# A change to a kernel

A Trainium2 kernel in raw Bass for eight cores. Each change is traced through the code before it is run; then its result is given, and at the end why.

## The inputs

From the reference program:

~~~python
D_MODEL = 1024
BATCH = 1
SEQ = 512
DEPTH = 2
N_EVEN = (DEPTH + 1) // 2
N_ODD = DEPTH // 2
D_FF = 2816
MIX_WIDTH = D_MODEL
ATTN_WIDTH = MIX_WIDTH // 2
DIFF_HEADS = 4
DIFF_HEAD_DIM = ATTN_WIDTH // (2 * DIFF_HEADS)
DIFF_V_DIM = 2 * DIFF_HEAD_DIM
POOL_WIDTH = MIX_WIDTH - ATTN_WIDTH
POOL_GROUPS = 4
POOL_GROUP_DIM = POOL_WIDTH // POOL_GROUPS
POOL_WINDOWS = (2, 4, 8, 16)
EVEN_IN = 3 * ATTN_WIDTH + POOL_WIDTH
CONV_WIDTH = 3
CONV_DIM = D_MODEL
Q_BLOCK = 128
EPS = 1e-6
kernel_name = "hybrid_diffattn_pool_shortconv_macaron"
_drawn_inputs = setup_inputs
def setup_inputs(seed: int = 0) -> dict:
    key = jax.random.key(seed)
    ks = iter(jax.random.split(key, 32))
    f32 = jnp.float32
    def nrm(shape, fan_in):
        return jax.random.normal(next(ks), shape, f32) * (fan_in ** -0.5)
    def gain(shape):
        return jnp.ones(shape, f32) + 0.05 * jax.random.normal(next(ks), shape, f32)
    return {
        "x": jax.random.normal(next(ks), (BATCH, SEQ, D_MODEL), f32),
        "ffn1_norm": gain((DEPTH, D_MODEL)),
        "ffn1_w_gate": nrm((DEPTH, D_MODEL, D_FF), D_MODEL),
        "ffn1_w_up": nrm((DEPTH, D_MODEL, D_FF), D_MODEL),
        "ffn1_w_down": nrm((DEPTH, D_FF, D_MODEL), D_FF),
        "ffn2_norm": gain((DEPTH, D_MODEL)),
        "ffn2_w_gate": nrm((DEPTH, D_MODEL, D_FF), D_MODEL),
        "ffn2_w_up": nrm((DEPTH, D_MODEL, D_FF), D_MODEL),
        "ffn2_w_down": nrm((DEPTH, D_FF, D_MODEL), D_FF),
        "mix_norm": gain((DEPTH, D_MODEL)),
        "even_w_in": nrm((N_EVEN, D_MODEL, EVEN_IN), D_MODEL),
        "even_w_out": nrm((N_EVEN, MIX_WIDTH, D_MODEL), MIX_WIDTH),
        "q_gain": gain((N_EVEN, DIFF_HEAD_DIM)),
        "k_gain": gain((N_EVEN, DIFF_HEAD_DIM)),
        "subln_gain": gain((N_EVEN, DIFF_V_DIM)),
        "lambda_q1": 0.1 * jax.random.normal(next(ks), (N_EVEN, DIFF_HEAD_DIM), f32),
        "lambda_k1": 0.1 * jax.random.normal(next(ks), (N_EVEN, DIFF_HEAD_DIM), f32),
        "lambda_q2": 0.1 * jax.random.normal(next(ks), (N_EVEN, DIFF_HEAD_DIM), f32),
        "lambda_k2": 0.1 * jax.random.normal(next(ks), (N_EVEN, DIFF_HEAD_DIM), f32),
        "w_pool": nrm((N_EVEN, POOL_GROUPS, POOL_GROUP_DIM, POOL_GROUP_DIM), POOL_GROUP_DIM),
        "pool_scale": gain((N_EVEN, POOL_WIDTH)),
        "odd_w_in": nrm((N_ODD, D_MODEL, 3 * CONV_DIM), D_MODEL),
        "conv_w": nrm((N_ODD, CONV_WIDTH, CONV_DIM), CONV_WIDTH),
        "odd_w_out": nrm((N_ODD, CONV_DIM, D_MODEL), CONV_DIM),
    }
def setup_inputs(seed=0):
    import zlib
    import numpy as np
    out = dict(_drawn_inputs(seed))
    spreads = {}
    factors = {'lambda_k2': 3.644}
    for name, (base, spread) in spreads.items():
        noise = np.random.default_rng([zlib.crc32(name.encode()), seed]).standard_normal(out[name].shape)
        drawn = base * np.exp(spread * noise) if base else spread * noise
        out[name] = __import__('jax').numpy.asarray(drawn.astype(out[name].dtype))
    for name, factor in factors.items():
        out[name] = (out[name] * factor).astype(out[name].dtype)
    return out
~~~

## The kernel

This version passes the check below. Parts that the changes do not touch are left out, as marked.

~~~python
from contextlib import ExitStack
import numpy as np
from concourse import mybir
F32 = mybir.dt.float32
F32R = mybir.dt.float32r
ALU = mybir.AluOpType
ACT = mybir.ActivationFunctionType
AX_X = mybir.AxisListType.X
CORES = 8
P = 128
D = 1024
T = 512
FF = 2816
NB = D // P
TB = T // P
FT = FF // P
GROUPS = (4, 3, 3, 3, 3, 3, 3)
# ... lines 18 to 21 left out
EPS = 1e-6
X_BLOCKS = (0, 1, 2, 4, 6, 8)
LAM_INIT = 0.8 - 0.6
MASKED = -1e30
OWN = T // CORES
ROWS = OWN + CONV - 1
POOL_ROWS = ROWS + max(WINDOWS) - 1
UNIT = 8 * P
CHUNK = 512
HALVES = D // CHUNK
HALF_NB = NB // 2
CHUNKS = [(c, min(CHUNK, FF - c)) for c in range(0, FF, CHUNK)]
RAW = 20
GX_SLOTS = 8
X_SLOTS = 2
EXTRA = GX_SLOTS + X_SLOTS
SPLIT = 4
MORE_SPLIT = 3
# ... lines 40 to 46 stand in the diff
U_K = FFN_UNITS
U_Q = U_K + 4
U_V = U_Q + 4
U_U = U_V + 4
U_EVEN_OUT = U_U + 4
U_FFN = [U_EVEN_OUT + 8, U_EVEN_OUT + 8 + FFN_UNITS]
U_ODD = U_FFN[1] + FFN_UNITS
U_ODD_OUT = U_ODD + 24
U_FFN.append(U_ODD_OUT + 8)
ODD_ORDER = (("c", 0), ("h", 0), ("c", 1), ("h", 1), ("b", 0), ("b", 1))
ODD_END = {which: U_ODD + 4 * (i + 1) for i, which in enumerate(ODD_ORDER)}
ODD_END["c", 0] += 2
UNITS = U_FFN[2] + FFN_UNITS
FFN_GU = 2 * NB * FF // UNIT
FFN_DOWN = FFN_UNITS - FFN_GU
FIRST_EXTRA = U_U + RAW
BEFORE_X = 10
FIRST_MORE = U_EVEN_OUT + 4
# ... lines 65 to 71 stand in the diff
COL_QGAIN = COL_PSCALE + HEADS
COL_KGAIN, COL_SUB, N_COLS = COL_QGAIN + 1, COL_QGAIN + 2, COL_QGAIN + 3
TURN_NORM = (2, 3, 4, 5)
FIRST_TILES = 2
FIRST_KS = ((0, 1), (2, 3), (4, 5), (6, 7))
WARM = 14
GATE_BANKS = (0, 2)
DOWN_BANKS = (4, 5, 6, 7)
SPREAD_BANK = 7
SUMS_AT, SPREAD_AT = 0, NB - 2
KV_BANK, Q_BANK, STAT_BANK, U_BANK = 0, 4, 5, 7
X_OWN_BANK = 6
KT_BANKS = (6, 7)
QT_BANK = 4
SCORE_BANK = 4
POOL_BANK = 7
WT_BANKS = (6, 6, 3, 3)
# ... lines 89 to 92 left out
RES_BANKS = (6, 7)
# ... lines 94 to 96 left out
def tile_bank(t):
    return (*GATE_BANKS, DOWN_BANKS[0])[t] if t <= FIRST_TILES else GATE_BANKS[(t - FIRST_TILES - 1) % 2]
# ... lines 99 to 104 left out
def stream_plan():
# ... lines 106 to 108 left out
    def rows(name, layer, k, nk, col, width=CHUNK):
        units.append([(name, layer, k + j, col, width) for j in range(nk)])
    def chunk(name, layer, col, width=CHUNK, ks=(0, NB)):
        nk = UNIT // width
        for k in range(ks[0], ks[1], nk):
            rows(name, layer, k, nk, col, width)
    def ffn(which, layer):
        gate, up, down = (f"{which}_w_{kind}" for kind in ("gate", "up", "down"))
        for ks in ((0, HALF_NB), (HALF_NB, NB)):
            chunk(gate, layer, 0, CHUNK, ks)
            chunk(up, layer, 0, CHUNK, ks)
        for col, width in CHUNKS[1:]:
            chunk(gate, layer, col, width)
            chunk(up, layer, col, width)
        for n in range(HALVES):
            chunk(down, layer, n * CHUNK, CHUNK, (0, FT))
    def out_projection(name, order):
        for ks in order:
            for n in range(HALVES):
                chunk(name, 0, n * CHUNK, CHUNK, ks)
    for q, n in enumerate(GROUPS):
        first = sum(GROUPS[:q])
        if q == 0:
            for ks in FIRST_KS:
                units.append([(f"ffn1_w_{kind}", 0, k, t * P, P)
                              for k in ks for t in range(FIRST_TILES) for kind in ("gate", "up")])
# ... lines 135 to 138 left out
        for i in range(0, len(tiles), UNIT // P):
            units.append(tiles[i:i + UNIT // P])
    for col in (1, 0, 2, 3):
        chunk("even_w_in", 0, col * CHUNK)
    for n, k in EVEN_OUT:
        rows("even_w_out", 0, k, 2, n * CHUNK)
    ffn("ffn2", 0)
    ffn("ffn1", 1)
    for which, half in ODD_ORDER:
        col = "bch".index(which) * D + half * CHUNK
        if (which, half) == ("c", 0):
            for ks in ((0, HALF_NB), (HALF_NB, NB)):
                chunk("odd_w_in", 0, col, CHUNK, ks)
                chunk("odd_w_in", 0, col + D, CHUNK, ks)
        elif (which, half) != ("h", 0):
# ... lines 154 to 157 left out
def raw_slots():
    slots, uses, before = [], [], []
    last, count = {}, {}
    oldest = [u % RAW for u in sorted(range(FIRST_EXTRA, FIRST_EXTRA + RAW), key=lambda u: u + 3 * (u - RAW in WHOLE))]
# ... lines 162 to 165 left out
    for u in range(UNITS):
# ... lines 167 to 173 left out
def split_slots():
    slots, before, counts, last = [], [], [], {}
    count, first = 0, None
    for u in range(UNITS):
        if u in WHOLE:
            slots.append(None)
            before.append(None)
        else:
            if u < FIRST_MORE:
                slot = count % SPLIT
            else:
                first = count if first is None else first
                at = (count - first) % (SPLIT + MORE_SPLIT)
# ... lines 187 to 193 left out
def build(nc, x_in, stream, params, w_pool, lambdas, mask_in, windows_in, ident_in, pairs_in, halo_in, out):
    raw_slot, raw_use, slot_before = raw_slots()
    split_slot, split_before, split_count = split_slots()
    with ExitStack() as ctx:
# ... lines 198 to 221 left out
        with nc.sbuf_tensor("hs", [P, FT, 2, ROWS], F32R) as hs:
            pass
        with nc.sbuf_tensor("hs_pairs", [P, FT, 2, OWN], F32R) as hs_pairs:
            pass
        with nc.sbuf_tensor("kT", [P, HEADS, T], F32) as kT:
# ... lines 227 to 232 left out
        with nc.sbuf_tensor("gs_pairs", [P, NB, 2, OWN], F32R) as gs_pairs:
            pass
        with nc.sbuf_tensor("wT", [P, HEADS, TB, ROWS], F32) as wT:
            pass
        gs = sb("gs", [P, NB, 2, ROWS], F32R)
        with nc.sbuf_tensor("pool_w", [P, HEADS, P], F32) as pool_w:
            pass
        ys = sb("ys", [P, NB, 2, ROWS], F32R)
        g32 = sb("g32", [P, NB, ROWS])
        x_tok = sb("x_tok", [ROWS, D])
# ... lines 243 to 245 left out
        act_tok = sb("act_tok", [P, 2, CHUNK])
        hid_tok = sb("hid_tok", [P, 2, CHUNK])
        square_tok = sb("square_tok", [P, 2, CHUNK])
# ... lines 249 to 272 left out
        ps = ctx.enter_context(nc.psum_tensor("ps", [P, 8, T], F32))
# ... lines 274 to 295 left out
        (tok_new, tok_squared, tok_norm, xT_ps, g32_new, ghi_done, gs_ready, tok_silu,
         hid_new, hidT_ps, hs_hi, hs_ready, c_taken, z_new, b_taken, zT_ps, bT_ps, z_taken, conv_new, conv_hi,
         conv_ready, factor_ps, factor_ready, pair_gate, pair_up, pair_ps, pair_silu, pair_new, pair_hi,
         pair_ready, pair_low, step, pool_step) = (sem(n) for n in (
             "tok_new tok_squared tok_norm xT_ps g32_new ghi_done gs_ready tok_silu "
             "hid_new hidT_ps hs_hi hs_ready c_taken z_new b_taken zT_ps bT_ps z_taken conv_new conv_hi "
             "conv_ready factor_ps factor_ready pair_gate pair_up pair_ps pair_silu pair_new pair_hi "
             "pair_ready pair_low step pool_step").split())
        def raw_unit(u):
            slot = raw_slot[u]
            return raw[:, slot, :] if slot < RAW else raw_more[:, slot - RAW, :]
# ... lines 307 to 311 left out
        def splittable(u, used):
            return u < UNITS and (split_before[u] is None or split_before[u] < used)
        def down_last(q, m):
            i = down_order(GROUPS[q]).index((m, GROUPS[q] - 1))
            return U_DOWN[q] + i // (UNIT // P), i % (UNIT // P) == UNIT // P - 1
# ... lines 317 to 319 left out
        def hidden_count(f, c):
            return len(CHUNKS) * f + c + 1
        def up_end(f, c):
            return U_FFN[f] + sum(2 * NB * width // UNIT for _, width in CHUNKS[:c + 1])
        def gate_end(f, c):
            return up_end(f, c) - (NB * CHUNKS[c][1] // UNIT if c else HALF_NB * CHUNK // UNIT)
        def turn_end(s, n):
            if s in (0, 3):
                return (U_EVEN_OUT, U_ODD_OUT)[s // 3] + 6 + 2 * n
            return U_FFN[{1: 0, 2: 1, 4: 2}[s]] + FFN_GU + (n + 1) * FFN_DOWN // HALVES
# ... lines 330 to 335 left out
        def _(sp):
            def load(u):
                if slot_before[u] in WHOLE:
                    sp.wait_ge(w_used, slot_before[u] + 1)
                elif slot_before[u] is not None:
# ... lines 341 to 345 left out
                sp.dma_start(raw_unit(u), stream[u]).then_inc(raw_in[raw_slot[u]], 16)
# ... lines 347 to 349 left out
            sp.dma_start(raw_unit(0)[:, 0:CHUNK], stream[0, :, 0:CHUNK]).then_inc(first_half, 16)
            sp.dma_start(raw_unit(0)[:, CHUNK:], stream[0, :, CHUNK:]).then_inc(raw_in[raw_slot[0]], 16)
# ... lines 352 to 355 left out
            for dst, src in ((lam_rows[:, :, :], lambdas), (ident[:, :], ident_in), (mask, mask_in),
                             (windows, windows_in), (pool_w[:, :, :], w_pool), (halo[:, :], halo_in),
                             (pairs[:, :], pairs_in[:, 0:OWN]), (repeat[:, :], pairs_in[0:OWN, OWN:])):
                sp.dma_start(dst, src).then_inc(consts_in, 16)
            for u in range(4, UNITS):
                load(u)
            for n in range(HALVES):
                sp.wait_ge(tok_new, 2 * 4 + n + 1)
                sp.dma_start(out[:, n * CHUNK:(n + 1) * CHUNK],
                             x_tok[0:OWN, n * CHUNK:(n + 1) * CHUNK]).then_inc(stored, 16)
# ... lines 366 to 368 left out
        def _(pool):
# ... lines 370 to 372 left out
            for r in range(2):
# ... lines 374 to 378 left out
                for m in range(NB):
                    pool.wait_ge(sq_done, NB * r + m + 1)
                    pool.tensor_tensor(acc[:, :], acc[:, :], squares[:, m % 2, :],
                                       ALU.add).then_inc(sq_added, 1)
                    pool.wait_ge(sq_added, NB * r + m + 1)
            steps = [0]
            def then(instruction):
                steps[0] += 1
                instruction.then_inc(pool_step, 1)
                pool.wait_ge(pool_step, steps[0])
            def inverse_root(r, mean, total, count, power):
                then(pool.tensor_scalar(mean, total, 1.0 / count, EPS, ALU.mult, ALU.add))
# ... lines 391 to 393 left out
            for i in range(TB + 1):
                rows = P if i < TB else ROWS
                pool.wait_ge(qk_summed, i + 1)
                inverse_root(qk_rs[0:rows, i, :], qk_ms[0:rows, i, :], qk_ss[0:rows, i, :], HD,
                             minus_half[0:rows, :]).then_inc(qk_factors, 1)
            for i in range(HEADS // PAIR_HEADS):
                own = slice(i * PAIR_HEADS, (i + 1) * PAIR_HEADS)
                pool.wait_ge(o_summed, i + 1)
                inverse_root(o_rs[:, own], o_ms[:, own], o_ss[:, own], P,
                             minus_half[0:ROWS, 0:PAIR_HEADS]).then_inc(o_factors, 1)
            for s in range(len(TURN_NORM)):
                pool.wait_ge(tok_squared, 2 * s + 2)
                then(pool.tensor_tensor(ms1[:, :], ss[:, 0:1], ss[:, 1:2], ALU.add))
                inverse_root(R2[:, :], ms1[:, :], ms1[:, :], D, minus_half[0:ROWS, 0:1]).then_inc(tok_norm, 1)
        @block.tensor
        def _(pe):
            def wait_unit(u):
                if u in WHOLE:
# ... lines 412 to 419 stand in the diff
                pe.matmul(dst, hi, moving_lo, start=False, stop=False)
                return pe.matmul(dst, lo, moving_hi, start=False, stop=end)
            def row_product(dst, tokens_hi, tokens_lo, u, i, width, begin, end):
                hi, lo = (w[:, i * width:(i + 1) * width] for w in split_unit(u))
# ... lines 424 to 442 stand in the diff
                return u
            def row_units(bank, tokens, u, ks, n_k, width=CHUNK, rows=ROWS, first_k=0, last_k=None):
                per_unit = UNIT // width
                last_k = n_k - 1 if last_k is None else last_k
                for j, k in enumerate(range(*ks)):
                    if j % per_unit == 0:
# ... lines 449 to 455 stand in the diff
                    if j % per_unit == per_unit - 1:
                        done.then_inc(w_used, 1)
                        u += 1
                return u
            def square_sums(bank, signal):
                for tb in range(TB):
                    done = pe.matmul(ps[:, bank, tb:tb + 1], acc[:, tb * P:(tb + 1) * P], ones[:, 0:1],
                                     start=True, stop=True)
                done.then_inc(signal, 1)
            def first_tiles():
                banks = [tile_bank(t) + kind for t in range(FIRST_TILES) for kind in range(2)]
                hi, lo = split_unit(0)
                pe.wait_ge(hi_first, 1)
                pe.wait_ge(xhi_done, 1)
                for i, bank in enumerate(banks):
                    pe.matmul(ps[:, bank, :], hi[:, i * P:(i + 1) * P], gx[:, 0, 0, :], start=True, stop=False)
                pe.wait_ge(gx_ready, 1)
                for i, bank in enumerate(banks):
                    pe.matmul(ps[:, bank, :], hi[:, i * P:(i + 1) * P], gx[:, 0, 1, :], start=False, stop=False)
                pe.wait_ge(lo_first, 1)
                for i, bank in enumerate(banks):
                    pe.matmul(ps[:, bank, :], lo[:, i * P:(i + 1) * P], gx[:, 0, 0, :], start=False, stop=False)
                for u, ks in enumerate(FIRST_KS):
                    wait_unit(u)
                    for k in ks[u == 0:]:
                        pe.wait_ge(gx_ready, k + 1)
                        for i, bank in enumerate(banks):
                            done = tile_product(ps[:, bank, :], u, k % 2 * len(banks) + i,
# ... lines 484 to 503 left out
            def down(q, u0):
                tiles, per_unit = GROUPS[q], UNIT // P
                if q == 0:
                    pe.wait_ge(up_scaled, FIRST_TILES + 1)
                for i, (m, k) in enumerate(down_order(tiles)):
# ... lines 509 to 511 left out
                    if i % per_unit == 0:
                        wait_unit(u0 + i // per_unit)
                    if m == 0:
                        pe.wait_ge(h_ready, sum(GROUPS[:q]) + k + 1)
                    done = tile_product(ps[:, DOWN_BANKS[tile % len(DOWN_BANKS)], :], u0 + i // per_unit, i % per_unit,
                                        h[:, k, 0, :], h[:, k, 1, :], k == 0, k == tiles - 1)
                    if i % per_unit == per_unit - 1:
# ... lines 519 to 525 left out
            for q, tiles in enumerate(GROUPS):
# ... lines 527 to 529 left out
                down(q, U_DOWN[q])
            def all_tokens(u0, j):
                wait_unit(u0 + j)
                ks = (2 * j, 2 * j + 1)
                if j < NB // 2 - 1:
                    order = [(k, tb) for k in ks for tb in range(TB)]
                else:
                    order = [(k, tb) for tb in range(TB) for k in ks]
                pe.wait_ge(gx_ready, NB + ks[1] + 1)
                for k, tb in order:
                    own = slice(tb * P, (tb + 1) * P)
                    done = row_product(ps[:, KV_BANK + tb, :], gx[:, k, 0, own], gx[:, k, 1, own],
                                       u0 + j, k - ks[0], CHUNK, k == 0, k == NB - 1)
# ... lines 543 to 545 left out
            pe.wait_ge(up_scaled, FT)
# ... lines 547 to 608 left out
            row_units(U_BANK, gx_own, U_U, (0, NB), NB, rows=POOL_ROWS)
# ... lines 610 to 620 left out
            for g in range(HEADS):
                done = pe.matmul(ps[:, POOL_BANK, g * ROWS:(g + 1) * ROWS], pool_w[:, g, :], g32[:, g, :],
# ... lines 623 to 625 left out
            def transpose_tokens(s, n):
                pe.wait_ge(tok_new, 2 * s + n + 1)
                for j in range(HALF_NB):
                    at = n * CHUNK + j * P
                    done = pe.transpose(ps[:, TURN_BANKS[n], j * ROWS:(j + 1) * ROWS], x_tok[:, at:at + P],
                                        ident[0:ROWS, 0:ROWS])
                done.then_inc(xT_ps, 1)
            def first_chunks(s, u, banks, units=row_units, gs=gs):
                pe.wait_ge(g32_new if u in WHOLE else gs_ready, 2 * s + 1)
# ... lines 635 to 640 left out
                pe.wait_ge(g32_new if u in WHOLE else gs_ready, 2 * s + 2)
# ... lines 642 to 644 left out
                if s == 3:
                    pe.wait_ge(tok_norm, s + 1)
                    pe.matmul(ps[:, FACTOR_BANK, 0:1], repeat[:, :], R2[0:OWN, 0:1], start=True,
                              stop=True).then_inc(factor_ps, 1)
                return units(banks[1], gs, u, (HALF_NB, NB), NB)
            def transpose_hidden(f, c):
# ... lines 651 to 654 left out
                for j in range(CHUNKS[c][1] // P):
# ... lines 656 to 658 left out
            def ffn(f, s):
                u = first_chunks(s, U_FFN[f], (0, 1))
                for c in range(1, len(CHUNKS)):
                    if c >= 2:
                        pe.wait_ge(hid_new, hidden_count(f, c - 2))
                    width = CHUNKS[c][1]
                    u = row_units(GATE_BANKS[c % 2], gs, u, (0, NB), NB, width)
                    transpose_hidden(f, c - 1)
                    u = row_units(GATE_BANKS[c % 2] + 1, gs, u, (0, NB), NB, width)
                last = len(CHUNKS) - 1
                pe.wait_ge(hs_ready, hidden_count(f, last - 2))
                u = row_units(RES_BANKS[0], hs, u, (0, 8), FT)
                transpose_hidden(f, last)
                pe.wait_ge(hs_ready, hidden_count(f, last - 1))
                u = row_units(RES_BANKS[0], hs, u, (8, 4 * last), FT)
                pe.wait_ge(hs_ready, hidden_count(f, last))
                u = row_units(RES_BANKS[0], hs, u, (4 * last, FT), FT)
                u = row_units(RES_BANKS[1], hs, u, (0, 6), FT)
                transpose_tokens(s + 1, 0)
                row_units(RES_BANKS[1], hs, u, (6, FT), FT)
            def add_pairs(c):
                pe.wait_ge(pair_up, c + 1)
                pe.wait_ge(pair_gate, c + 1)
                if c >= 2:
                    pe.wait_ge(pair_new, c - 1)
                for kind, src in enumerate((act_tok, hid_tok)):
                    for j in range(CHUNKS[c][1] // P):
                        at = kind * CHUNK // 2 + j * OWN
                        done = pe.matmul(ps[:, TURN_BANKS[c % 2], at:at + OWN], src[:, c % 2, j * P:(j + 1) * P],
                                         pairs[:, :], start=True, stop=True)
                done.then_inc(pair_ps, 1)
            def last_ffn(s):
                u = first_chunks(s, U_FFN[2], (0, 1), pair_units, gs_pairs)
                for c in range(1, len(CHUNKS)):
                    if c >= 2:
# ... lines 694 to 700 stand in the diff
                last = len(CHUNKS) - 1
                for c in range(last):
                    pe.wait_ge(pair_ready, c + 1)
                    u = pair_units(RES_BANKS[0], hs_pairs, u, (4 * c, 4 * c + 4), FT)
                    if c == 1:
# ... lines 706 to 712 stand in the diff
                    done = pe.transpose(ps[:, OT_BANKS[i], hd * ROWS:(hd + 1) * ROWS],
                                        act_tok[0:ROWS, 0, hd * P:(hd + 1) * P], ident[0:ROWS, 0:ROWS])
                done.then_inc(oT_ps, 1)
            for i, (n, k) in enumerate(EVEN_OUT):
                if i == 0:
                    pe.wait_ge(pool_scaled, 1)
                if i == 2:
                    transpose_weights(3)
                if U_EVEN_OUT + i not in WHOLE:
                    pe.wait_ge(pool_ready, 1)
                if i == 3:
                    transpose_heads(0)
                    weigh_values(3)
                    pe.wait_ge(y_ready, 1)
                if i == 5:
                    transpose_heads(1)
# ... lines 729 to 731 left out
                row_units(RES_BANKS[n], ys, U_EVEN_OUT + i, (k, k + 2), NB, first_k=HALF_NB, last_k=HALF_NB - 1)
            ffn(0, 0)
            ffn(1, 1)
            def transpose_conv(half, bank, src, ready, done_sem):
                pe.wait_ge(ready, half + 1)
                for j in range(HALF_NB):
                    done = pe.transpose(ps[:, bank, j * ROWS:(j + 1) * ROWS],
                                        src[0:ROWS, half, j * P:(j + 1) * P], ident[0:ROWS, 0:ROWS])
# ... lines 740 to 751 left out
            transpose_conv(0, BT_BANK, square_tok, b_taken, bT_ps)
            u = row_units(ODD_BANKS[1][2], gs, u, (middle, NB), NB)
            pe.wait_ge(conv_ready, 1)
            u = row_units(RES_BANKS[0], ys, u, (0, HALF_NB), NB)
            transpose_conv(1, BT_BANK, square_tok, b_taken, bT_ps)
            u = row_units(RES_BANKS[1], ys, u, (0, HALF_NB), NB)
            pe.wait_ge(conv_ready, 2)
            u = row_units(RES_BANKS[0], ys, u, (HALF_NB, NB), NB)
            u = row_units(RES_BANKS[1], ys, u, (HALF_NB, NB - 2), NB)
            transpose_tokens(3, 0)
            row_units(RES_BANKS[1], ys, u, (NB - 2, NB), NB)
            last_ffn(3)
        @block.scalar
        def _(act):
            rounded = [0]
            def ahead(used, before=UNITS):
                while rounded[0] < before and splittable(rounded[0], used):
                    u = rounded[0]
                    rounded[0] += 1
                    if u in WHOLE:
                        continue
                    act.wait_ge(raw_in[raw_slot[u]], 16 * (raw_use[u] + 1))
                    if split_before[u] is not None:
                        act.wait_ge(w_used, split_before[u] + 1)
                    act.activation(split_unit(u)[0], raw_unit(u), ACT.Copy).then_inc(hi_done, 1)
# ... lines 777 to 791 left out
            act.activation(split_unit(0)[0][:, 0:CHUNK], raw_unit(0)[:, 0:CHUNK], ACT.Copy).then_inc(hi_first, 1)
# ... lines 793 to 795 left out
            act.activation(split_unit(0)[0][:, CHUNK:], raw_unit(0)[:, CHUNK:], ACT.Copy).then_inc(hi_done, 1)
# ... lines 797 to 878 left out
            def take_heads(i):
                part = slice(i * PAIR_HEADS * P, (i + 1) * PAIR_HEADS * P)
                act.wait_ge(o_ps, (i + 1) * PAIR_HEADS)
                act.activation(act_tok[0:ROWS, 0, part], ps[0:ROWS, O_BANKS[i], part], ACT.Copy)
                act.activation(square_tok[0:ROWS, 0, part], ps[0:ROWS, O_BANKS[i], part],
# ... lines 884 to 912 left out
            act.activation(g32[:, 0:HEADS, :],
# ... lines 914 to 918 left out
            act.activation(ys[:, HEADS:NB, 0, :], g32[:, HEADS:NB, :], ACT.Copy).then_inc(pool_hi, 1)
# ... lines 920 to 926 left out
            def square_half(s, n):
                act.wait_ge(tok_new, 2 * s + n + 1)
                act.activation(square_tok[0:ROWS, n, :], x_tok[:, n * CHUNK:(n + 1) * CHUNK], ACT.Square,
                               accum_out=ss[:, n:n + 1]).then_inc(tok_squared, 1)
            def round_half(s, n):
                act.wait_ge(g32_new, 2 * s + n + 1)
                blocks = slice(n * HALF_NB, (n + 1) * HALF_NB)
                dst, rows = (gs_pairs, OWN) if s == 3 else (gs, ROWS)
                act.activation(dst[:, blocks, 0, :], g32[:, blocks, 0:rows], ACT.Copy).then_inc(ghi_done, 1)
            def turn(s, transposed, next_u):
                ahead(turn_end(s, 0) - LAG)
                square_half(s, 0)
                ahead(transposed - LAG)
                round_half(s, 0)
                ahead(turn_end(s, 1) - LAG)
# ... lines 942 to 945 left out
            def take_hidden(f, c):
                act.wait_ge(hidT_ps, hidden_count(f, c))
                tiles = CHUNKS[c][1] // P
# ... lines 949 to 951 left out
            def ffn(f, s):
                for c, (_, width) in enumerate(CHUNKS):
                    ahead(gate_end(f, c) - LAG)
# ... lines 955 to 958 left out
                    act.activation(act_tok[0:ROWS, c % 2, 0:width], ps[0:ROWS, GATE_BANKS[c % 2], 0:width],
# ... lines 960 to 962 left out
                    ahead(up_end(f, c) - LAG)
                ahead(U_FFN[f] + FFN_GU + 4 - LAG)
                take_hidden(f, len(CHUNKS) - 1)
            def by_channel(kind, c):
                return ps[:, TURN_BANKS[c % 2], kind * CHUNK // 2:kind * CHUNK // 2 + CHUNKS[c][1] // 2]
            def last_ffn():
                def silu(c):
                    act.wait_ge(pair_ps, c + 1)
                    if c >= 2:
                        act.wait_ge(pair_new, c - 1)
                    act.activation(square_tok[:, 0, c % 2 * CHUNK // 2:c % 2 * CHUNK // 2 + CHUNKS[c][1] // 2],
                                   by_channel(0, c), ACT.Silu).then_inc(pair_silu, 1)
                def round_pairs(c):
                    tiles = CHUNKS[c][1] // P
                    act.wait_ge(pair_new, c + 1)
                    act.activation(hs_pairs[:, 4 * c:4 * c + tiles, 0, :],
                                   square_tok[:, 1, c % 2 * CHUNK // 2:c % 2 * CHUNK // 2 + CHUNKS[c][1] // 2]
                                   .rearrange("p (a n) -> p a n", n=OWN), ACT.Copy).then_inc(pair_hi, 1)
# ... lines 981 to 987 stand in the diff
                            act.wait_ge(factor_ready, 1)
                        act.wait_ge(w_used, end)
                        if c >= 2:
                            act.wait_ge(pair_ps, c - 1)
                        act.activation(dst[:, c % 2, 0:width], ps[:, GATE_BANKS[c % 2] + kind, 0:width],
# ... lines 993 to 1007 stand in the diff
                                   scale=0.5).then_inc(pair_low, 1)
            turn(0, U_EVEN_OUT + 7, U_FFN[0])
            ffn(0, 0)
            turn(1, U_FFN[0] + FFN_GU + FFN_DOWN // HALVES + 3, U_FFN[1])
            ffn(1, 1)
            turn(2, U_FFN[1] + FFN_GU + FFN_DOWN // HALVES + 3, U_ODD)
            def round_conv(half):
                act.wait_ge(conv_new, half + 1)
                act.activation(ys[:, half * HALF_NB:(half + 1) * HALF_NB, 0, 0:OWN],
                               g32[:, half * HALF_NB:(half + 1) * HALF_NB, 0:OWN], ACT.Copy).then_inc(conv_hi, 1)
            def take_c(half, end):
                ahead(end - LAG)
                act.wait_ge(w_used, end)
                act.wait_ge(tok_norm, 3)
                act.activation(act_tok[0:ROWS, half, :], ps[0:ROWS, ODD_BANKS[half][0], :], ACT.Copy,
                               scale=R2[:, 0:1]).then_inc(c_taken, 1)
            def take_b(half, end):
                ahead(end - LAG)
                act.wait_ge(w_used, end)
                act.activation(square_tok[0:ROWS, half, :], ps[0:ROWS, ODD_BANKS[half][2], :], ACT.Copy,
                               scale=R2[:, 0:1]).then_inc(b_taken, 1)
            def take_z(half):
                zT = ps[:, ZT_BANK, 0:HALF_NB * ROWS].rearrange("p (k n) -> p k n", n=ROWS)
                act.wait_ge(zT_ps, half + 1)
                act.activation(zb[:, half, :, CONV - 1:], zT[:, :, 0:OWN], ACT.Copy)
                act.activation(zb[:, half, :, 0:CONV - 1], zT[:, :, OWN:ROWS], ACT.Copy,
# ... lines 1034 to 1046 left out
            turn(3, U_ODD_OUT + 7, U_FFN[2])
            last_ffn()
        @block.vector
        def _(dve):
            steps = [0]
            def then(instruction):
                steps[0] += 1
                instruction.then_inc(step, 1)
                dve.wait_ge(step, steps[0])
            rest = [0]
            def ahead(used, before=UNITS):
                while rest[0] < before and splittable(rest[0], used):
                    rest_of_unit()
            def rest_of_unit():
                u = rest[0]
                rest[0] += 1
                if u not in WHOLE:
                    hi, lo = split_unit(u)
                    dve.wait_ge(hi_done, split_count[u])
                    dve.tensor_tensor(lo, raw_unit(u), hi, ALU.subtract).then_inc(lo_done, 1)
            def lead(end):
                ahead(end - LAG, end + LEAD)
            def rest_of_gx(r, m):
                dve.wait_ge(xhi_done, NB * r + m + 1)
                dve.scalar_tensor_tensor(gx[:, m, 1, :], x[:, m, :], cols[:, NB * r + m:NB * r + m + 1],
                                         gx[:, m, 0, :], ALU.mult, ALU.subtract).then_inc(gx_ready, 1)
            def rest_of_first(part, rounded, split):
                dve.wait_ge(rounded, 1)
                dve.tensor_tensor(split_unit(0)[1][:, part], raw_unit(0)[:, part], split_unit(0)[0][:, part],
# ... lines 1076 to 1078 left out
            rest_of_first(slice(CHUNK, UNIT), hi_done, lo_done)
# ... lines 1080 to 1087 left out
            then(dve.tensor_tensor(lam_prod[:, :, :], lam_rows[:, 0:2, :], lam_rows[:, 2:4, :], ALU.mult))
            dve.reduce_sum(lam_sum[:, :], lam_prod[:, :, :], AX_X).then_inc(lam_sum_ready, 1)
            dve.tensor_scalar(sub_gain[:, :], cols[:, COL_SUB:COL_SUB + 1], 1.0 - LAM_INIT, None, ALU.mult)
            dve.memset(lam_pair[:, 0:1], 1.0)
            dve.wait_ge(norm_spread, 1)
            dve.tensor_scalar(ms4[:, :], ps[:, SPREAD_BANK, 0:TB], 1.0 / D, EPS, ALU.mult,
                              ALU.add).then_inc(norm_ms, 1)
            ahead(2)
            dve.wait_ge(norm_root, 1)
            dve.tensor_tensor(gbuf[:, :].rearrange("p (a n) -> p a n", n=P),
                              ident[:, :].unsqueeze(1).to_broadcast([P, TB, P]),
                              Rc[:, :].unsqueeze(2).to_broadcast([P, TB, P]), ALU.mult).then_inc(norm_diagonal, 1)
# ... lines 1100 to 1103 left out
            def hidden(t, slot, u):
                bank = tile_bank(t)
                ahead(tile_end(t, u, 1) - LAG)
                dve.wait_ge(w_used, tile_end(t, u, 1))
                dve.tensor_tensor(gbuf[:, :], ps[:, bank, :], R[:, :], ALU.mult).then_inc(gate_scaled, 1)
                ahead(tile_end(t, u, 2) - LAG)
# ... lines 1110 to 1112 left out
                dve.tensor_tensor(ubuf[:, :], ps[:, bank + 1, :], R[:, :], ALU.mult).then_inc(up_scaled, 1)
                dve.wait_ge(up_scaled, t + 1)
                dve.wait_ge(silu_done, t + 1)
                dve.tensor_tensor(ubuf[:, :], ubuf[:, :], gbuf[:, :], ALU.mult).then_inc(h_new, 1)
# ... lines 1117 to 1120 left out
            for q, tiles in enumerate(GROUPS):
                for t in range(tiles):
                    hidden(sum(GROUPS[:q]) + t, t, U_GU[q] + 2 * t)
                for m in range(NB):
# ... lines 1125 to 1130 left out
                    dve.scalar_tensor_tensor(x[:, m, :], ps[:, DOWN_BANKS[(NB * q + m) % len(DOWN_BANKS)], :], 0.5,
                                             x[:, m, :], ALU.mult, ALU.add).then_inc(x_new, 1)
# ... lines 1133 to 1137 left out
            dve.tensor_scalar(ms4[:, :], ps[:, STAT_BANK, 0:TB], 1.0 / D, EPS, ALU.mult,
                              ALU.add).then_inc(rc_ms, 1)
# ... lines 1140 to 1145 left out
            def norm_qk(i, rows):
                by_head = qk_tok[0:rows, i, :].rearrange("p (a n) -> p a n", n=HD)
                dve.wait_ge(qk_factors, i + 1)
                dve.tensor_tensor(by_head, by_head,
                                  qk_rs[0:rows, i, :].unsqueeze(2).to_broadcast([rows, 2 * HEADS, HD]),
                                  ALU.mult).then_inc(qk_normed, 1)
# ... lines 1152 to 1165 left out
            def row_maxima(hd):
# ... lines 1167 to 1170 left out
                dve.tensor_scalar(nbias[:, hd % 2, :], mx[:, hd % 2, :], -HD ** -0.5, None,
                                  ALU.mult).then_inc(bias_ready, 1)
            def combine(hd):
# ... lines 1174 to 1178 left out
                dve.scalar_tensor_tensor(probs[:, hd % 2, 0, :], probs[:, hd % 2, 0, :], rec[:, hd % 2, 0:1],
                                         probs[:, hd % 2, 1, :], ALU.mult, ALU.add).then_inc(probs_ready, 1)
# ... lines 1181 to 1186 left out
            def norm_heads(i):
# ... lines 1188 to 1190 left out
                dve.tensor_tensor(by_head, by_head, o_rs[:, i * PAIR_HEADS:(i + 1) * PAIR_HEADS].unsqueeze(2)
                                  .to_broadcast([ROWS, PAIR_HEADS, P]), ALU.mult).then_inc(o_normed, 1)
            def rest_of_heads(i):
                own = slice(i * PAIR_HEADS, (i + 1) * PAIR_HEADS)
                dve.wait_ge(y_hi, i + 1)
                dve.scalar_tensor_tensor(ys[:, own, 1, :],
                                         ps[:, OT_BANKS[i], i * PAIR_HEADS * ROWS:(i + 1) * PAIR_HEADS * ROWS]
                                         .rearrange("p (a n) -> p a n", n=ROWS), sub_gain[:, 0:1],
                                         ys[:, own, 0, :], ALU.mult, ALU.subtract).then_inc(y_ready, 1)
# ... lines 1200 to 1202 left out
            then(dve.tensor_tensor(lam_pair[:, 1:2], lam_exp[:, 1:2], lam_exp[:, 0:1], ALU.subtract))
            then(dve.tensor_scalar(lam_pair[:, 1:2], lam_pair[:, 1:2], -LAM_INIT, None, ALU.add))
# ... lines 1205 to 1215 left out
            dve.tensor_tensor(g32[:, HEADS:NB, :],
                              ps[:, POOL_BANK, 0:HEADS * ROWS].rearrange("p (a n) -> p a n", n=ROWS),
                              spread(cols[:, COL_PSCALE:COL_PSCALE + HEADS], ROWS), ALU.mult).then_inc(pool_scaled, 1)
            dve.wait_ge(pool_scaled, 1)
            dve.wait_ge(pool_hi, 1)
            dve.tensor_tensor(ys[:, HEADS:NB, 1, :], g32[:, HEADS:NB, :], ys[:, HEADS:NB, 0, :],
# ... lines 1222 to 1233 left out
            def residual(s, n, coefficient):
                lead(turn_end(s, n))
                dve.wait_ge(w_used, turn_end(s, n))
                if s == 0:
                    dve.wait_ge(x_own_ready, 2)
                half = slice(n * CHUNK, (n + 1) * CHUNK)
                dve.scalar_tensor_tensor(x_tok[:, half], ps[0:ROWS, RES_BANKS[n], :], coefficient, x_tok[:, half],
                                         ALU.mult, ALU.add).then_inc(tok_new, 1)
            def split_half(s, n):
                blocks = slice(n * HALF_NB, (n + 1) * HALF_NB)
                at = NB * TURN_NORM[s] + n * HALF_NB
                dve.wait_ge(xT_ps, 2 * s + n + 1)
                dve.tensor_tensor(g32[:, blocks, :], xT(n), spread(cols[:, at:at + HALF_NB], ROWS),
                                  ALU.mult).then_inc(g32_new, 1)
                dve.wait_ge(g32_new, 2 * s + n + 1)
                dve.wait_ge(ghi_done, 2 * s + n + 1)
                dst, rows = (gs_pairs, OWN) if s == 3 else (gs, ROWS)
                dve.tensor_tensor(dst[:, blocks, 1, :], g32[:, blocks, 0:rows], dst[:, blocks, 0, :],
# ... lines 1252 to 1260 left out
            def split_hidden(f, c):
                tiles = CHUNKS[c][1] // P
# ... lines 1263 to 1266 left out
            def ffn(f, s):
                dve.wait_ge(tok_norm, s + 1)
                for c, (_, width) in enumerate(CHUNKS):
# ... lines 1270 to 1278 left out
                    dve.scalar_tensor_tensor(hid_tok[0:ROWS, c % 2, 0:width],
                                             ps[0:ROWS, GATE_BANKS[c % 2] + 1, 0:width], R2[:, 0:1],
                                             act_tok[0:ROWS, c % 2, 0:width], ALU.mult,
                                             ALU.mult).then_inc(hid_new, 1)
                ahead(U_FFN[f] + FFN_GU + 4 - LAG)
                split_hidden(f, len(CHUNKS) - 1)
            def last_ffn():
                def multiply(c):
                    part = slice(c % 2 * CHUNK // 2, c % 2 * CHUNK // 2 + CHUNKS[c][1] // 2)
                    dve.wait_ge(pair_silu, c + 1)
                    dve.tensor_tensor(square_tok[:, 1, part],
                                      ps[:, TURN_BANKS[c % 2], CHUNK // 2:CHUNK // 2 + CHUNKS[c][1] // 2],
                                      square_tok[:, 0, part], ALU.mult).then_inc(pair_new, 1)
                def rest_of_pairs(c):
                    part = slice(c % 2 * CHUNK // 2, c % 2 * CHUNK // 2 + CHUNKS[c][1] // 2)
                    tiles = CHUNKS[c][1] // P
                    dve.wait_ge(pair_new, c + 1)
                    dve.wait_ge(pair_hi, c + 1)
                    dve.tensor_tensor(hs_pairs[:, 4 * c:4 * c + tiles, 1, :],
                                      square_tok[:, 1, part].rearrange("p (a n) -> p a n", n=OWN),
                                      hs_pairs[:, 4 * c:4 * c + tiles, 0, :], ALU.subtract).then_inc(pair_ready, 1)
                down = U_FFN[2] + FFN_GU
                for c in range(len(CHUNKS)):
                    end = gate_end(2, c + 1) + PAIR_LEAD if c + 1 < len(CHUNKS) else down + LAST_LEAD
                    ahead(UNITS, end)
# ... lines 1304 to 1318 stand in the diff
            ffn(1, 1)
            turn(2, U_FFN[1] + FFN_GU + FFN_DOWN // HALVES + 3, U_ODD, 0.5)
            def gate_h(half, end):
                lead(end)
                dve.wait_ge(w_used, end)
                dve.wait_ge(tok_norm, 3)
                dve.wait_ge(c_taken, half + 1)
                dve.scalar_tensor_tensor(hid_tok[0:ROWS, half, :], ps[0:ROWS, ODD_BANKS[half][1], :], R2[:, 0:1],
                                         act_tok[0:ROWS, half, :], ALU.mult, ALU.mult).then_inc(z_new, 1)
            def convolve(half):
                total = g32[:, half * HALF_NB:(half + 1) * HALF_NB, 0:OWN]
                def tap(j):
                    at = COL_CONV + NB * j + half * HALF_NB
                    return spread(cols[:, at:at + HALF_NB], OWN)
                def conv_term(j):
                    return squares[:, j - 1, 0:HALF_NB * OWN].rearrange("p (k n) -> p k n", n=OWN)
                dve.wait_ge(z_taken, half + 1)
                for j in range(CONV):
                    term = conv_term(j) if j else total
                    done = dve.tensor_tensor(term, zb[:, half, :, j:j + OWN], tap(j), ALU.mult)
                then(done)
                for j in range(1, CONV):
                    then(dve.tensor_tensor(total, total, conv_term(j), ALU.add))
            def gate_conv(half):
                bT = ps[:, BT_BANK, 0:HALF_NB * ROWS].rearrange("p (k n) -> p k n", n=ROWS)
                blocks = slice(half * HALF_NB, (half + 1) * HALF_NB)
                dve.wait_ge(bT_ps, half + 1)
                dve.tensor_tensor(g32[:, blocks, 0:OWN], g32[:, blocks, 0:OWN], bT[:, :, 0:OWN],
                                  ALU.mult).then_inc(conv_new, 1)
                dve.wait_ge(conv_new, half + 1)
                dve.wait_ge(conv_hi, half + 1)
                dve.tensor_tensor(ys[:, blocks, 1, 0:OWN], g32[:, blocks, 0:OWN], ys[:, blocks, 0, 0:OWN],
# ... lines 1351 to 1361 left out
            turn(3, U_ODD_OUT + 7, U_FFN[2], 1.0)
            last_ffn()
def token_order(core):
    start = core * OWN
    near = list(range(OWN)) + list(range(OWN - ROWS, 0)) + list(range(OWN - POOL_ROWS, OWN - ROWS))
    near = [(start + t) % T for t in near]
    return near + [t for t in range(T) if t not in near]
def lay_out(w):
    w = {name: np.asarray(a) for name, a in w.items()}
    stream = np.empty((UNITS, P, UNIT), np.float32)
    for u, blocks in enumerate(stream_plan()):
        at = 0
        for name, layer, k, col, width in blocks:
            stream[u, :, at:at + width] = w[name][layer, k * P:(k + 1) * P, col:col + width]
            at += width
    gains = [w["ffn1_norm"][0], w["mix_norm"][0], w["ffn2_norm"][0],
             w["ffn1_norm"][1], w["mix_norm"][1], w["ffn2_norm"][1]]
    rows = [g.reshape(NB, P) for g in gains]
    rows += [w["conv_w"][0].reshape(CONV * NB, P), w["pool_scale"][0].reshape(HEADS, P)]
    rows += [np.tile(w[name][0], 2)[None] for name in ("q_gain", "k_gain")] + [w["subln_gain"]]
    lambdas = np.stack([w[name][0] for name in ("lambda_q1", "lambda_q2", "lambda_k1", "lambda_k2")])
    shared = {
        "stream": stream,
        "params": np.ascontiguousarray(np.concatenate(rows).T),
# ... lines 1386 to 1388 left out
        "pairs_in": np.ascontiguousarray(np.concatenate(
            [np.tile(np.eye(OWN, dtype=np.float32), (2, 1)), np.tile(np.eye(OWN, dtype=np.float32), (2, 2))], 1)),
    }
    by_core = []
    for core in range(CORES):
        order = np.array(token_order(core))
        mask = np.where(order[:ROWS, None] >= order[None, :], 0.0, MASKED).astype(np.float32)
        start = core * OWN
        windows = np.zeros((POOL_ROWS, len(WINDOWS), ROWS), np.float32)
        near = [start + t for t in list(range(OWN)) + list(range(OWN - ROWS, 0))
                + list(range(OWN - POOL_ROWS, OWN - ROWS))]
# ... lines 1400 to 1404 left out
        tokens = w["x"][0][order]
        by_core.append(dict(
            shared, x_in=np.ascontiguousarray(tokens.reshape(T, NB, P).transpose(2, 1, 0)), mask_in=mask,
# ... lines 1408 to 1411 left out
def kernel(**inputs):
# ... lines 1413 to 1417 left out
    out = nc.dram_tensor("out", (OWN, D), F32, kind="ExternalOutput").ap()
# ... lines 1419 to 1421 left out
~~~

## The check

Each version is built for the chip and then run in the instruction-level simulator with its race detector on. The run must end, and the outputs must be finite and agree with the reference within bounds. A version can fail by a data race, a semaphore race, a deadlock, NaN or inf, wrong values, a read of memory that it has not written, or a refusal by the build. The simulator fills memory that was never written with NaN and refuses most reads of bytes that still belong to an earlier tile.

## Change 1, to the kernel above

~~~diff
--- before.py
+++ after.py
@@ -40,7 +40,8 @@
 LAG = 2
 LEAD = 3
 PAIR_LEAD = 5
-LAST_LEAD = 7
+LAST_LEAD = 6
+LAST_ACT = 2
 FFN_UNITS = 3 * D * FF // (P * UNIT)
 U_GU = [3 * sum(GROUPS[:q]) for q in range(len(GROUPS))]
 U_DOWN = [u + 2 * tiles for u, tiles in zip(U_GU, GROUPS)]
@@ -65,7 +66,7 @@
 MORE_OVER_H = 2
 WHOLE = {U_EVEN_OUT, U_EVEN_OUT + 1, U_FFN[0], U_FFN[0] + 4}
 WHOLE |= {U_ODD + u for u in (9, 14)} | {U_ODD_OUT + u for u in (1, 5)}
-WHOLE |= {U_FFN[2] + u for u in (1, 3, 4, 9, 17, 25, 33)}
+WHOLE |= {U_FFN[2] + u for u in (1, 3, 4, 11, 19, 27, 35)} | {UNITS - 1}
 N_NORMS = 6
 COL_CONV = N_NORMS * NB
 COL_PSCALE = COL_CONV + CONV * NB
@@ -412,8 +413,9 @@
                     pe.wait_ge(raw_in[raw_slot[u]], 16 * (raw_use[u] + 1))
                 else:
                     pe.wait_ge(lo_done, split_count[u])
-            def whole_product(dst, k, rows, u, i, width, begin, end):
-                return pe.matmul(dst, g32[:, k, 0:rows], raw_unit(u)[:, i * width:(i + 1) * width], start=begin, stop=end)
+            def whole_product(dst, tokens, u, i, width, begin, end, closed=False):
+                return pe.matmul(dst, tokens, raw_unit(u)[:, i * width:(i + 1) * width], start=begin, stop=end,
+                                 skip_group_check=closed)
             def tile_product(dst, u, i, moving_hi, moving_lo, begin, end):
                 hi, lo = (w[:, i * P:(i + 1) * P] for w in split_unit(u))
                 pe.matmul(dst, hi, moving_hi, start=begin, stop=False)
@@ -424,19 +426,26 @@
                 pe.matmul(dst, tokens_hi, hi, start=begin, stop=False)
                 pe.matmul(dst, tokens_hi, lo, start=False, stop=False)
                 return pe.matmul(dst, tokens_lo, hi, start=False, stop=end)
-            def pair_units(bank, tokens, u, ks, n_k, width=CHUNK):
+            def normed(k):
+                return g32[:, k, 0:OWN]
+            def last_hidden(k):
+                at = (len(CHUNKS) - 1) % 2 * CHUNK // 2 + (k - 4 * (len(CHUNKS) - 1)) * OWN
+                return square_tok[:, 1, at:at + OWN]
+            def pair_units(bank, tokens, u, ks, n_k, width=CHUNK, whole=normed, last_k=None):
                 per_unit = UNIT // width
+                last_k = n_k - 1 if last_k is None else last_k
                 dst = ps[:, bank, 0:width]
                 for j, k in enumerate(range(*ks)):
                     if j % per_unit == 0:
                         wait_unit(u)
                     if u in WHOLE:
-                        done = whole_product(ps[0:OWN, bank, 0:width], k, OWN, u, j % per_unit, width, False, False)
+                        done = whole_product(ps[0:OWN, bank, 0:width], whole(k), u, j % per_unit, width, False,
+                                             False, k > last_k)
                     else:
                         hi, lo = (w[:, j % per_unit * width:(j % per_unit + 1) * width] for w in split_unit(u))
                         both = tokens[:, k, :, :].rearrange("p a n -> p (a n)")
                         pe.matmul(dst, both, hi, start=k == 0, stop=False)
-                        done = pe.matmul(dst, both, lo, start=False, stop=k == n_k - 1)
+                        done = pe.matmul(dst, both, lo, start=False, stop=k == last_k)
                     if j % per_unit == per_unit - 1:
                         done.then_inc(w_used, 1)
                         u += 1
@@ -449,7 +458,7 @@
                         wait_unit(u)
                     dst, begin, end = ps[0:rows, bank, 0:width], k == first_k, k == last_k
                     if u in WHOLE:
-                        done = whole_product(dst, k, rows, u, j % per_unit, width, begin, end)
+                        done = whole_product(dst, g32[:, k, 0:rows], u, j % per_unit, width, begin, end)
                     else:
                         done = row_product(dst, tokens[:, k, 0, 0:rows], tokens[:, k, 1, 0:rows], u, j % per_unit,
                                            width, begin, end)
@@ -694,7 +703,8 @@
                         pe.wait_ge(pair_up, c - 1)
                         pe.wait_ge(pair_gate, c - 1)
                     width = CHUNKS[c][1]
-                    u = pair_units(GATE_BANKS[c % 2], gs_pairs, u, (0, NB), NB, width)
+                    last_k = NB - 3 if u + NB * width // UNIT - 1 in WHOLE else None
+                    u = pair_units(GATE_BANKS[c % 2], gs_pairs, u, (0, NB), NB, width, last_k=last_k)
                     add_pairs(c - 1)
                     pe.wait_ge(factor_ready, 1)
                     u = pair_units(GATE_BANKS[c % 2] + 1, gs_pairs, u, (0, NB), NB, width)
@@ -706,7 +716,7 @@
                         add_pairs(last)
                 pe.wait_ge(pair_ready, last + 1)
                 u = pair_units(RES_BANKS[0], hs_pairs, u, (4 * last, FT), FT)
-                pair_units(RES_BANKS[1], hs_pairs, u, (0, FT), FT)
+                pair_units(RES_BANKS[1], hs_pairs, u, (0, FT), FT, whole=last_hidden, last_k=FT - 3)
             def transpose_heads(i):
                 pe.wait_ge(o_normed, i + 1)
                 for hd in range(i * PAIR_HEADS, (i + 1) * PAIR_HEADS):
@@ -981,7 +991,7 @@
                 for c, (_, width) in enumerate(CHUNKS):
                     for kind, (end, dst, taken) in enumerate(((gate_end(2, c), act_tok, pair_gate),
                                                               (up_end(2, c), hid_tok, pair_up))):
-                        ahead(end - LAG)
+                        ahead(end - LAG, end + LAST_ACT)
                         if c == 0 and kind == 0:
                             act.wait_ge(factor_ps, 1)
                             act.activation(R2_pairs[:, :], ps[:, FACTOR_BANK, 0:1], ACT.Copy).then_inc(factor_ready, 1)
@@ -993,15 +1003,15 @@
                                        ACT.Copy, scale=R2_pairs[:, 0:1]).then_inc(taken, 1)
                         if c and kind == 0:
                             silu(c - 1)
-                            ahead(end)
+                            ahead(end, end + LAST_ACT)
                             round_pairs(c - 1)
                 down = U_FFN[2] + FFN_GU
-                ahead(down + 4 - LAG)
+                ahead(down + 4 - LAG, down + 4 + LAST_ACT)
                 silu(len(CHUNKS) - 1)
-                ahead(down + 4)
+                ahead(down + 4, down + 5 + LAST_ACT)
                 round_pairs(len(CHUNKS) - 1)
                 for n in range(HALVES):
-                    end = turn_end(4, n)
+                    end = turn_end(4, n) - n
                     ahead(end - LAG)
                     act.wait_ge(w_used, end)
                     act.activation(act_tok[0:OWN, n, :], ps[OWN:2 * OWN, RES_BANKS[n], :], ACT.Copy,
@@ -1304,15 +1314,14 @@
                     multiply(c)
                     ahead(UNITS, end + 2)
                     rest_of_pairs(c)
-                ahead(UNITS)
                 for n in range(HALVES):
                     half = slice(n * CHUNK, (n + 1) * CHUNK)
+                    ahead(UNITS)
+                    dve.wait_ge(pair_low, n + 1)
+                    then(dve.tensor_tensor(x_tok[0:OWN, half], x_tok[0:OWN, half], act_tok[0:OWN, n, :], ALU.add))
                     dve.wait_ge(w_used, turn_end(4, n))
-                    then(dve.scalar_tensor_tensor(x_tok[0:OWN, half], ps[0:OWN, RES_BANKS[n], :], 0.5,
-                                                  x_tok[0:OWN, half], ALU.mult, ALU.add))
-                    dve.wait_ge(pair_low, n + 1)
-                    dve.tensor_tensor(x_tok[0:OWN, half], x_tok[0:OWN, half], act_tok[0:OWN, n, :],
-                                      ALU.add).then_inc(tok_new, 1)
+                    dve.scalar_tensor_tensor(x_tok[0:OWN, half], ps[0:OWN, RES_BANKS[n], :], 0.5, x_tok[0:OWN, half],
+                                             ALU.mult, ALU.add).then_inc(tok_new, 1)
             turn(0, U_EVEN_OUT + 7, U_FFN[0], 1.0)
             ffn(0, 0)
             turn(1, U_FFN[0] + FFN_GU + FFN_DOWN // HALVES + 3, U_FFN[1], 0.5)
~~~

### Trace

**Step 1. Hunks in order.**
- Constants: `LAST_LEAD` goes from 7 to 6, and `LAST_ACT = 2` is new.
- `WHOLE`: the last FFN's 9, 17, 25, 33 become 11, 19, 27, 35, and `UNITS - 1` is added. This moves the split slot plan.
- `whole_product` takes a token operand and `closed`, passed as `skip_group_check`.
- `pair_units` gains `whole` and `last_k`; `last_hidden` reads `square_tok[:, 1, ...]`.
- `row_units` passes `g32[:, k, 0:rows]` explicitly.
- The gate call in `last_ffn` on PE gets `last_k = NB - 3` where its last unit is whole.
- The last down call gets `whole=last_hidden, last_k=FT - 3`.
- ScalarE `last_ffn`: `ahead` calls gain a second bound, and the final wait becomes `turn_end(4, n) - n`.
- VectorE tail: the two adds into `x_tok` swap order, with their waits.

**Step 2. Unit numbers.** `FFN_UNITS` = 3·1024·2816/(128·1024) = 66, `FFN_GU` = 44, `FFN_DOWN` = 22. Write units relative to U = `U_FFN[2]`. Chunk 0 uses 0,1 gate, 2,3 up, 4,5 gate, 6,7 up. Chunk 1 has gate 8–11 and up 12–15; chunk 2 has gate 16–19; chunk 5 (width 256) has gate 40,41 and up 42,43. Down is 44–54 and 55–65. So `UNITS - 1` is 65, holding k = 20, 21.

**Step 3. Is `last_k` right for each gate?** For c=1, u=8 and 8+4−1 = 11 is whole, so stop falls at k=5 and k=6,7 go through `whole_product` with `closed` true. For c=5, 40+2−1 = 41 is not whole, so None gives k=7. The whole products have start false on bytes written since k=0. The Trainium skill's page on PSUM says a matmul without `first_mm` adds where the bit is set, and that `last_mm` has no observable effect. The sum is right.

**Step 4. Does `last_hidden` read the right bytes?** `len(CHUNKS) - 1` = 5, so at = 256 for k=20 and 320 for k=21. `multiply(5)` writes part 256:384 of `square_tok[:, 1, ...]`. PE has passed `pe.wait_ge(pair_ready, last + 1)`, and VectorE raises that after `dve.wait_ge(pair_new, c + 1)`. `[128, 64]` is the stationary operand with fp32 raw weights, as with `g32`. The printed lines after it write `act_tok` and `x_tok`, not these bytes.

**Step 5. Early ScalarE read for n=1.** `end` = `UNITS - 1`, met once unit 64 is used. Unit 65 may then write `ps[0:OWN, RES_BANKS[1], ...]` while ScalarE reads partitions 64–127. These are quadrants 0,1 against 2,3 of one bank. The PSUM page reports that pairing clean, and the rows 64–127 are complete at k=19. No collision by that rule.

**Step 6. VectorE tail.** `dve.wait_ge(pair_low, n + 1)`, then the `act_tok` add under `then`, then `w_used`, then the PSUM add raising `tok_new`. The `then` wait orders the read of `x_tok` after its write, and `w_used` covers unit 65. Closed.

**Step 7. The ScalarE bound: are units below `end` rounded before `act.wait_ge(w_used, end)`?** `ahead` runs `while rounded[0] < before and splittable(...)`. With seven split slots, `split_before` lies at least seven units back, so below `end - LAG` for every u < end. `before` is end+2. Units up to end+1 get rounded, so that wait itself is safe.

**Step 8. Does anything else need more than end+1 while ScalarE is parked?** VectorE rounds the low part with `dve.wait_ge(hi_done, split_count[u])`, so it needs ScalarE's high part first. Its loop is `end = gate_end(2, c + 1) + PAIR_LEAD`, then `ahead(UNITS, end)`, then `multiply(c)`. For c=0: `up_end(2, 1)` = U+16, `gate_end(2, 1)` = U+12, plus `PAIR_LEAD` 5 gives U+17. With `used` = `UNITS`, `splittable` never stops it. So VectorE must finish 14, 15 and 16 before `multiply(0)`.

**Step 9. ScalarE by hand.**
- c=0 gate: end 6, `ahead(4, 8)`.
- c=0 up: end 8, `ahead(6, 10)`.
- c=1 gate: end 12, `ahead(10, 14)`, so unit 13 is the last rounded. Non-whole units are 0, 2, 5, 6, 7, 8, 9, 10, 12, 13, 14, so `split_before` of 13 is 5 and splittable. Wait for `w_used` 12 passes: 8, 9, 10 are split and 11 is whole.
- The copy raises `pair_gate` to 2. `silu(0)` waits `pair_ps` 1, met by `add_pairs(0)`, which needs `pair_up` and `pair_gate` of 1.
- `ahead(end, end + LAST_ACT)` is `ahead(12, 14)`: 14 < 14 is false, nothing is rounded.
- `round_pairs(0)` waits `act.wait_ge(pair_new, c + 1)`, value 1.

Only `multiply(0)` raises `pair_new` to 1.

**Step 10. Closing the loop.** VectorE does 12 and 13, then waits on `hi_done` for unit 14. ScalarE rounds 14 only at the c=1 up call, `ahead(14, 18)`, which stands after `round_pairs(0)`. PE uses 12 and 13, then waits on `lo_done` for 14. ScalarE waits on VectorE, VectorE on ScalarE.

Did the earlier form avoid this? There `ahead(end - LAG)` had no bound: with 9 and 17 whole, `split_before` of 16 is 8, below 10, so 16 was rounded before `silu(0)`. The cap removes exactly that lead.

**Step 11. Could ScalarE already be past 13 when `last_ffn` starts?** The printed part of `turn(3, ...)` reaches `ahead(turn_end(3, 1) - LAG)`, used = U−2; that stops at unit 7, as 8 has `split_before` −2. Part of `turn` is left out. Reaching unit 16 there would need used above U+8, that is, waiting for unit 8 to be consumed inside the turn. Nothing printed points to that.

**Step 12. Weighing.** The group closing, the new stationary operand, the early read and the tail all hold up. The ScalarE cap of end+2 against VectorE's unconditional end+5 makes a cycle at the last FFN's first pair chunk. It depends on no timing. The forecast is a hang, with ScalarE on `pair_new`, VectorE on `hi_done` and PE on `lo_done`.

Verdict before the run: it deadlocks (chance of passing: 4 in 100).

### Result

The version deadlocked.

~~~text
DeadlockException: Deadlock detected!
simulate(): machine quiescent with 28 timeline(s) still parked — deadlock:
  core 0 I-4427: parked on SemWait { wait: SyncWait { sync_type: semaphore, id: 143, ant_name: Some("lo_done"), wait_mode: sem_ge_imm, wait_value: Some(257), wait_reg: None }, receive_overhead_ns: 29 }
  core 0 I-5895: parked on SemWait { wait: SyncWait { sync_type: semaphore, id: 230, ant_name: Some("pair_new"), wait_mode: sem_ge_imm, wait_value: Some(1), wait_reg: None }, receive_overhead_ns: 8 }
  core 0 I-641: parked on SemWait { wait: SyncWait { sync_type: semaphore, id: 143, ant_name: Some("lo_done"), wait_mode: sem_ge_imm, wait_value: Some(257), wait_reg: None }, receive_overhead_ns: 0 }
[cut]
~~~

## Trying a fix

Step 10 found this cycle. The parked `pair_new` at 1 is `round_pairs(0)`; `lo_done` at 257 fits PE's unit 14, and the printed message is cut before any `hi_done`. ScalarE must round through `PAIR_LEAD` before `round_pairs`; widening that second `ahead` keeps the early cap.

~~~diff
--- before.py
+++ after.py
@@ -1004,5 +1004,5 @@
                         if c and kind == 0:
                             silu(c - 1)
-                            ahead(end, end + LAST_ACT)
+                            ahead(end, end + PAIR_LEAD)
                             round_pairs(c - 1)
                 down = U_FFN[2] + FFN_GU
~~~

Before `round_pairs(0)` ScalarE now rounds units 14 to 16, whose split slots were freed by unit 8 or earlier, below the 12 used. Later chunks keep the same margin, and before `multiply(5)` VectorE needs units below down+6 against ScalarE's down+7. The risks are the left-out slot plans and a fault in the early read or closed groups that the hang hid; both look smaller than the cure. Chance of passing: 87 in 100.

The patched version passed the check.

The pass confirms that rounding through `PAIR_LEAD` before `round_pairs` breaks the cycle in the simulator; the patched version was not run on a chip. It cures the fault and gives up part of the change: the cap of two units past `end` at that call becomes five. The printed lines show no other fault to mend. The forecast's slot claim, "freed by unit 8 or earlier", and the unit given to `lo_done` rest on left-out lines.

## Why change 1 failed

The forecast's cycle is real. The rule comes from the code: an engine must not wait for a count that another engine raises only behind a wait for work which the first engine does after its own wait. Before the change no bound on units held ScalarE back there, only the freeing of split slots, and those freed early enough. A chip would hang too, since no increment could arrive.

The trace in hindsight. The forecast was right, and steps 8 to 10 decided it. Step 11 rested on left-out lines of `turn` and said so; the deadlock bears it out. The failing run alone left open the closed groups, the early quadrant read and the VectorE tail. The patched version keeps all three and passes, so the simulator accepts them together; on a chip they were not run.

To carry over. When a bound is put on how far one engine prepares units ahead, compare it with how many units the next engine in the chain demands before the instruction the first engine then waits on.
